# A change to a kernel

A Trainium2 kernel in Tile for eight cores. Each change is traced through the code before it is run; then its result is given, and at the end why.

## The inputs

From the reference program:

~~~python
D_MODEL = 1024
BATCH = 1
SEQ = 256
DEPTH = 1
CHUNK = 64
N_ATTN_HEADS = 8
HEAD_DIM = 64
D_ATTN = N_ATTN_HEADS * HEAD_DIM
LEFT_CHUNKS = 8
BAND = (LEFT_CHUNKS + 1) * CHUNK
REL_MAX = 128
REL_MIN = -(CHUNK - 1)
N_REL = REL_MAX - REL_MIN + 1
D_CONV = D_MODEL - D_ATTN
CONV_WIDTH = 31
D_MIX = D_ATTN + D_CONV
D_IN_COLS = 3 * D_ATTN + 2 * D_CONV
N_EXPERTS = 32
TOP_K = 4
D_EXPERT = D_MODEL
SWIGLU_ALPHA = 1.702
SWIGLU_LIMIT = 7.0
RMS_EPS = 1e-5
LN_EPS = 1e-5
kernel_name = "hymba_conformer_chunkattn_moe_block"
_drawn_inputs = setup_float32
def setup_float32(seed: int = 0) -> dict:
    key = jax.random.key(0)
    ks = jax.random.split(key, 20)
    f32 = jnp.float32
    L = DEPTH
    def nrm(k, shape, scale):
        return scale * jax.random.normal(k, shape, f32)
    return {
        "x": nrm(ks[0], (BATCH, SEQ, D_MODEL), 1.0),
        "norm_mix_g": 1.0 + nrm(ks[1], (L, D_MODEL), 0.02),
        "w_in": nrm(ks[2], (L, D_MODEL, D_IN_COLS), D_MODEL ** -0.5),
        "conv_dw_w": nrm(ks[3], (L, CONV_WIDTH, D_CONV), CONV_WIDTH ** -0.5),
        "conv_dw_b": nrm(ks[4], (L, D_CONV), 0.02),
        "conv_ln_g": 1.0 + nrm(ks[5], (L, D_CONV), 0.02),
        "conv_ln_b": nrm(ks[6], (L, D_CONV), 0.02),
        "rel_bias": nrm(ks[7], (L, N_ATTN_HEADS, N_REL), 0.1),
        "w_out": nrm(ks[8], (L, D_MIX, D_MODEL), D_MIX ** -0.5),
        "norm_ffn_g": 1.0 + nrm(ks[9], (L, D_MODEL), 0.02),
        "router_w": nrm(ks[10], (L, D_MODEL, N_EXPERTS), D_MODEL ** -0.5),
        "router_b": nrm(ks[11], (L, N_EXPERTS), 0.01),
        "exp_w_gate": nrm(ks[12], (L, N_EXPERTS, D_MODEL, D_EXPERT), D_MODEL ** -0.5),
        "exp_b_gate": nrm(ks[13], (L, N_EXPERTS, D_EXPERT), 0.02),
        "exp_w_up": nrm(ks[14], (L, N_EXPERTS, D_MODEL, D_EXPERT), D_MODEL ** -0.5),
        "exp_b_up": nrm(ks[15], (L, N_EXPERTS, D_EXPERT), 0.02),
        "exp_w_down": nrm(ks[16], (L, N_EXPERTS, D_EXPERT, D_MODEL), D_EXPERT ** -0.5),
        "exp_b_down": nrm(ks[17], (L, N_EXPERTS, D_MODEL), 0.02),
        "norm_final_g": 1.0 + nrm(ks[18], (D_MODEL,), 0.02),
    }
def setup_float32(seed=0):
    import zlib
    import numpy as np
    out = dict(_drawn_inputs(seed))
    spreads = {}
    factors = {'exp_b_gate': 6.565, 'exp_b_up': 8.0, 'exp_b_down': 6.317, 'norm_final_g': 2.904}
    for name, (base, spread) in spreads.items():
        noise = np.random.default_rng([zlib.crc32(name.encode()), seed]).standard_normal(out[name].shape)
        drawn = base * np.exp(spread * noise) if base else spread * noise
        out[name] = __import__('jax').numpy.asarray(drawn.astype(out[name].dtype))
    for name, factor in factors.items():
        out[name] = (out[name] * factor).astype(out[name].dtype)
    return out
def setup_inputs():
    return {k: jnp.asarray(v).astype(jnp.bfloat16) for k, v in setup_float32(0).items()}
~~~

## The kernel

This version passes the check below. Parts that the changes do not touch are left out, as marked.

~~~python
import concourse.bass as bass
import concourse.tile as tile
from concourse import mybir
ACT = mybir.ActivationFunctionType
OP = mybir.AluOpType
AX = mybir.AxisListType
BF = mybir.dt.bfloat16
F32 = mybir.dt.float32
F16 = mybir.dt.float16
GROUPS = [list(range(8))]
ALL = ("core_a", "core_b", "hbm")
CAP = 64
NE = 4
LIM = 7.0
def input_shard_spec():
    return {
        "w_in": (None, None, ALL),
        "conv_dw_w": (None, None, ALL),
        "conv_dw_b": (None, ALL),
        "conv_ln_g": (None, ALL),
        "conv_ln_b": (None, ALL),
        "rel_bias": (None, ALL, None),
        "exp_w_gate": (None, ALL, None, None),
        "exp_b_gate": (None, ALL, None),
        "exp_w_up": (None, ALL, None, None),
        "exp_b_up": (None, ALL, None),
        "exp_w_down": (None, ALL, None, None),
        "exp_b_down": (None, ALL, None),
    }
def kernel(tc: tile.TileContext, ins: dict, outs: list) -> None:
    nc = tc.nc
    out = outs[0]
    pe, dve, act, pool, sp = nc.tensor, nc.vector, nc.scalar, nc.gpsimd, nc.sync
    from contextlib import ExitStack
    with ExitStack() as stack:
        cst = stack.enter_context(tc.sbuf_pool(name="cst", bufs=1))
        wrk = stack.enter_context(tc.sbuf_pool(name="wrk", bufs=1))
        c4 = stack.enter_context(tc.sbuf_pool(name="c4", bufs=5))
        wp = stack.enter_context(tc.sbuf_pool(name="wp", bufs=8))
        ps = stack.enter_context(tc.psum_pool(name="ps", bufs=1))
        dr = stack.enter_context(tc.tile_pool(name="dr", bufs=1, space=bass.MemoryType.DRAM))
        def bank(k, dt=F32, name=None):
            return ps.tile([128, 512 if dt == F32 else 1024], dt, tag=f"b{k}", name=name or f"bank{k}")
        def big(name, dt=BF):
            return c4.tile([128, 2112], dt, tag="c4", name=name)
        seq = tc.keep_in_program_order
        neghalf = cst.tile([128, 2], F32, name="neghalf")
        dve.memset(neghalf[:], -0.5)
        warm = cst.tile([128, 1], F32, name="warm")
# ... lines 50 to 52 left out
        for t in range(2):
            sp.dma_start(out=xt[:, t, :], in_=ins["x"][0, t * 128:(t + 1) * 128, :])
        onesb = cst.tile([128, 128], BF, name="onesb")
        dve.memset(onesb[:], 1.0)
        pid = nc.partition_id()
        w_in = ins["w_in"][0].rearrange("(k p) c -> p k c", p=128)
        wi = wrk.tile([128, 8, 320], BF, tag="p5", name="wi")
        for i in range(4):
            sp.dma_start(out=wi[:, 2 * i:2 * i + 2, :], in_=w_in[:, 2 * i:2 * i + 2, :])
        wo = wrk.tile([128, 1024], BF, tag="p2d", name="wo")
        gm = wrk.tile([8, 128], BF, name="gm")
        cw = wrk.tile([32, 2, 64], BF, name="cw")
        Ed = dr.tile([1, 512], BF, name="Ed")
        Bm = wrk.tile([128, 256], BF, tag="Bm", name="Bm")
        rb_ = ins["rel_bias"][0, 0:1, :]
        def toeplitz(src, off, rows, cols):
            return bass.AP(src.tensor, src.offset + off, [[1, rows], [1, cols]])
        row = wrk.tile([1, 2432], BF, tag="row", name="row")
        R_FG, R_NG, R_LG, R_LB, R_RB, R_CB = 0, 1024, 2048, 2112, 2176, 2208
        ident = cst.tile([128, 128], BF, name="ident")
        identh = cst.tile([128, 128], F16, name="identh")
        identf = cst.tile([128, 128], F32, name="identf")
        pool.affine_select(out=identh[:], in_=onesb[:], compare_op=OP.is_equal, fill=0.0, base=0, pattern=[[-1, 128]], channel_multiplier=1)
        eps = cst.tile([128, 1], F32, name="eps")
        dve.memset(eps[:], 1e-5)
        dve.memset(cw[:], 0.0)
        pool.dma_start(out=gm[:], in_=ins["norm_mix_g"][0:1, :].rearrange("o (k p) -> (o k) p", p=128))
        pool.dma_start(out=cw[0:31, 0, :], in_=ins["conv_dw_w"][0])
        pool.dma_start(out=cw[1:32, 1, :], in_=ins["conv_dw_w"][0])
        dve.tensor_copy(out=ident[:], in_=identh[:])
        bg = wrk.tile([128, 128], BF, name="bg")
        bu = wrk.tile([128, 128], BF, name="bu")
        dve.memset(bg[:], 0.0)
        dve.memset(bu[:], 0.0)
        flip = cst.tile([128, 128], BF, name="flip")
        pool.affine_select(out=flip[:], in_=onesb[:], compare_op=OP.is_equal, fill=0.0, base=-127, pattern=[[1, 128]], channel_multiplier=1)
        bdn = wrk.tile([NE, 1024], BF, tag="p2e", name="bdn")
        hc = wrk.tile([128, 288], F16, name="hc")
        dve.memset(hc[:, 0:32], 0.0)
        def late_loads():
            yield lambda: sp.dma_start(out=Ed[0:1, 64:256], in_=ins["rel_bias"][0, 0:1, :])
            yield lambda: sp.dma_start(out=Ed[0:1, 0:64], in_=ins["rel_bias"][0, 0:1, 0:64])
            yield lambda: sp.dma_start(out=Ed[0:1, 256:384].unsqueeze(2), in_=ins["rel_bias"][0, 0:1, 191:192].unsqueeze(1).to_broadcast([1, 128, 1]))
            yield lambda: sp.dma_start(out=wo[0:64, :], in_=ins["w_out"][0, bass.ds(pid * 64, 64), :])
            yield lambda: sp.dma_start(out=row[0:1, R_CB:R_CB + 64], in_=ins["conv_dw_b"][0:1, :])
            yield lambda: sp.dma_start(out=Bm[:], in_=toeplitz(Ed[0:1, 0:384], 0, 128, 256))
            yield lambda: sp.dma_start(out=row[0:1, R_LG:R_LG + 64], in_=ins["conv_ln_g"][0:1, :])
            yield lambda: sp.dma_start(out=row[0:1, R_LB:R_LB + 64], in_=ins["conv_ln_b"][0:1, :])
            yield lambda: sp.dma_start(out=wo[64:128, :], in_=ins["w_out"][0, bass.ds(pid * 64 + 512, 64), :])
            yield lambda: sp.dma_start(out=bdn[:], in_=ins["exp_b_down"][0])
            yield lambda: sp.dma_start(out=bg[0:32, :], in_=ins["exp_b_gate"][0].rearrange("e (f p) -> (e f) p", p=128))
            yield lambda: sp.dma_start(out=bu[0:32, :], in_=ins["exp_b_up"][0].rearrange("e (f p) -> (e f) p", p=128))
        W = {}
        stream = []
        late = late_loads()
        def load_w(kind, e):
            t = wp.tile([128, 8, 1024], BF, tag="w", name=f"w_{kind}{e}")
            src = ins[{"g": "exp_w_gate", "u": "exp_w_up", "d": "exp_w_down"}[kind]][0, e]
            src = src.rearrange("(k p) f -> p k f", p=128)
            if (kind, e) == ("d", 3):
                cuts = [(slice(0, 8), slice(i * 256, (i + 1) * 256)) for i in range(3)]
                cuts += [(slice(a, b), slice(768, 1024)) for a, b in ((0, 4), (4, 6), (6, 8))]
            else:
                cuts = [(slice(i, i + 1), slice(0, 1024)) for i in range(8)]
            for ks, fs in cuts:
                d = sp.dma_start(out=t[:, ks, fs], in_=src[:, ks, fs])
                back = 4
                if len(stream) >= back:
                    tc.add_manual_dep(d.ins, stream[-back].ins.name, mybir.DependencyInfo(mybir.DependencyClass.Sync, mybir.DependencyReason.DATA), reason="pace the stream")
                stream.append(d)
                nxt = next(late, None)
                if nxt:
                    nxt()
            W[kind, e] = t
        ORDER = [(kind, e) for e in range(NE) for kind in "gu"] + [("d", e) for e in range(NE)]
        for kind, e in ORDER:
            load_w(kind, e)
        def heat(k, n):
            pj = bank(k, name="heat")
            for _ in range(n):
                seq(pe.matmul(pj[:, 0:512], lhsT=onesb[:], rhs=onesb[:].unsqueeze(1).to_broadcast([128, 4, 128]), start=True, stop=True))
        heat(7, 13)
        ss = wrk.tile([128, 4], F32, name="ss")
        junk = wrk.tile([128, 1024], BF, tag="p2a", name="junk")
        junk2 = wrk.tile([128, 1024], BF, tag="p2b", name="junk2")
# ... lines 138 to 141 left out
        ms = wrk.tile([128, 2], F32, name="ms")
        dve.tensor_tensor(out=ms[:], in0=ss[:, 0:2], in1=ss[:, 2:4], op=OP.add)
        dve.tensor_scalar(out=ms[:], in0=ms[:], scalar1=1.0 / 1024, scalar2=1e-5, op0=OP.mult, op1=OP.add)
        rs = wrk.tile([128, 2], F32, name="rs")
        seq(pool.tensor_tensor(out=rs[:], in0=ms[:], in1=neghalf[:], op=OP.pow))
        xs_ = big("xs", F16)
        xs = xs_[:, 0:2048].rearrange("p (t f) -> p t f", t=2)
        for h in range(2):
            for t in range(2):
                sl = slice(h * 512, (h + 1) * 512)
                seq(dve.tensor_scalar(out=xs[:, t, sl], in0=xt[:, t, sl], scalar1=rs[:, t:t + 1], scalar2=None, op0=OP.mult))
        seq(dve.tensor_copy(out=identf[:], in_=identh[:]))
        rwb = wrk.tile([128, 4, 64], BF, name="rwb")
        seq(pool.dma_start(out=row[0:1, R_FG:R_FG + 1024], in_=ins["norm_ffn_g"][0:1, :]))
        seq(pool.dma_start(out=row[0:1, R_NG:R_NG + 1024], in_=ins["norm_final_g"].rearrange("(o f) -> o f", o=1)))
        seq(pool.dma_start(out=row[0:1, R_RB:R_RB + 32], in_=ins["router_b"][0:1, :]))
        seq(pool.dma_start(out=rwb[:], in_=ins["router_w"][0].rearrange("(j m h) e -> m j (h e)", j=4, h=2)))
        utri = cst.tile([128, 128], BF, name="utri")
        pool.affine_select(out=utri[:], in_=onesb[:], compare_op=OP.is_gt, fill=0.0, base=0, pattern=[[1, 128]], channel_multiplier=-1)
        iotac = cst.tile([128, CAP], F32, name="iotac")
        pool.iota(iotac[:], pattern=[[1, CAP]], base=1, channel_multiplier=0, allow_small_or_imprecise_dtypes=True)
        pg = bank(6, BF)
        pe.transpose(pg[:, 0:8], gm[:], ident[0:8, 0:8])
        gT = wrk.tile([128, 8], F32, name="gT")
        act.copy(out=gT[:], in_=pg[:, 0:8])
        pw = bank(5, BF)
        pe.transpose(pw[:, 0:32], cw[:].rearrange("k s c -> k (s c)"), ident[0:32, 0:32])
        cwT = wrk.tile([128, 32], BF, name="cwT")
        act.mul(out=cwT[:], in_=pw[:, 0:32], mul=0.5)
        snd = big("snd", F16)
        pool.memset(snd[0:64, 0:2048], 0.0)
        hT = big("hT", F16)[:, 0:2048].rearrange("p (k n) -> p k n", k=8)
        for k in range(8):
# ... lines 175 to 182 left out
        for i, (c0, n) in enumerate(((0, 128), (128, 128), (256, 64))):
# ... lines 184 to 198 left out
        with tc.collective(replica_groups=GROUPS, shared_outs=[rcv[0:64, 0:2048]], sems=1, stream="sp") as cc:
# ... lines 200 to 202 left out
        id64 = wrk.tile([128, 64], BF, name="id64")
        with nc.allow_low_precision(reason="0/1 entries"):
            seq(dve.tensor_reduce(out=id64[:], in_=ident[:].rearrange("p (s c) -> p c s", s=2), axis=AX.X, op=OP.add))
        D = wrk.tile([128, 16, 64], BF, tag="p2c", name="D")
        seq(dve.tensor_tensor(out=D[:], in0=id64[:].unsqueeze(1).to_broadcast([128, 16, 64]),
                              in1=cwT[:].rearrange("p (u s) -> p u s", s=2)[:, :, 0:1].to_broadcast([128, 16, 64]), op=OP.mult))
        sel16 = wrk.tile([128, 16], BF, name="sel16")
        selT = wrk.tile([128, 2, 32], BF, name="selT")
        G32 = wrk.tile([128, 32], F32, name="G32")
        G = cst.tile([128, 4, 32], F32, name="G")
# ... lines 213 to 215 left out
        selown = wrk.tile([128, 2, 32], BF, name="selown")
# ... lines 217 to 221 left out
        seq(dve.tensor_reduce(out=G32[:], in_=identf[:].rearrange("p (j i) -> p i j", i=32), axis=AX.X, op=OP.add))
        pool.tensor_copy(out=G[:], in_=G32[:].unsqueeze(1).to_broadcast([128, 4, 32]))
        s32 = wrk.tile([32, 4], F32, name="s32")
        seq(dve.tensor_reduce(out=s32[:], in_=identf[0:32, 0:32].rearrange("p (r k) -> p k r", k=4), axis=AX.X, op=OP.add))
        seq(dve.tensor_scalar(out=s32[:], in0=s32[:], scalar1=1.0 / 512, scalar2=None, op0=OP.mult))
        selCB = wrk.tile([128, 2, 32], BF, name="selCB")
        with nc.allow_low_precision(reason="0/1 entries"):
            seq(dve.tensor_reduce(out=selCB[:], in_=ident[:].rearrange("p (s c i) -> p c i s", s=2, c=2), axis=AX.X, op=OP.add))
        def strip(i, lo=0, n=256):
            return rcv[0:64, bass.ds((pid + 8 * i) // 5 * 256 + lo, n)]
        pb = bank(0)
        for lo, n, src in ((0, 64, R_CB), (64, 64, R_LG), (128, 64, R_LB), (192, 32, R_RB)):
            pe.matmul(pb[:, lo:lo + n], lhsT=onesb[0:1, :], rhs=row[0:1, src:src + n], start=True, stop=True)
        qT = wrk.tile([64, 256], F16, tag="qT", name="qT")
        kT = wrk.tile([64, 256], F16, tag="kT", name="kT")
        seq(act.mul(out=qT[:], in_=strip(0), mul=0.125))
        seq(dve.tensor_copy(out=kT[:], in_=strip(1)))
        th = wrk.tile([64, 256], F32, tag="k1a", name="th")
        seq(act.activation(out=th[:], in_=strip(4), func=ACT.Tanh, scale=0.5))
        dve.scalar_tensor_tensor(out=hc[0:64, 30:286], in0=th[:], scalar=1.0, in1=strip(3), op0=OP.add, op1=OP.mult)
        dve.scalar_tensor_tensor(out=hc[64:128, 31:287], in0=th[:], scalar=1.0, in1=strip(3), op0=OP.add, op1=OP.mult)
        v = wrk.tile([128, 2, 64], F16, name="v")
# ... lines 244 to 253 left out
        nmx = wrk.tile([128, 2], F32, name="nmx")
        sm = wrk.tile([128, 2], F32, name="sm")
        P = wrk.tile([128, 384], F16, name="P")
        rsm = wrk.tile([128, 2], F32, name="rsm")
# ... lines 258 to 265 left out
        cbb = wrk.tile([128, 224], F32, name="cbb")
        act.copy(out=cbb[:, 0:64], in_=pb[:, 0:64])
        act.mul(out=cbb[:, 64:192], in_=pb[:, 64:192], mul=0.5)
        act.copy(out=cbb[:, 192:224], in_=pb[:, 192:224])
        def bc2(ap):
            return ap.unsqueeze(1).to_broadcast([128, 2, 64])
        cv = wrk.tile([128, 2, 64], F32, tag="cv", name="cv")
        dve.tensor_tensor(out=cv[:], in0=pcv[:, 0:128].rearrange("p (t c) -> p t c", t=2), in1=bc2(cbb[:, 0:64]), op=OP.add)
        cs = wrk.tile([128, 4], F32, name="cs")
        cq = wrk.tile([128, 2, 64], F32, tag="cq", name="cq")
        seq(dve.tensor_reduce(out=cs[:, 0:2], in_=cv[:], axis=AX.X, op=OP.add))
        seq(dve.tensor_tensor(out=cq[:], in0=cv[:], in1=cv[:], op=OP.mult))
        seq(dve.tensor_reduce(out=cs[:, 2:4], in_=cq[:], axis=AX.X, op=OP.add))
        pst = bank(6)
        seq(pe.transpose(pst[0:4, 0:128], cs[:], identf[:]))
        st = wrk.tile([4, 128], F32, name="st")
        seq(dve.tensor_copy(out=st[:], in_=pst[0:4, 0:128]))
        sta = wrk.tile([32, 128], F32, name="sta")
# ... lines 284 to 286 left out
        mix = wrk.tile([128, 2, 128], F16, name="mix")
# ... lines 288 to 290 left out
        PT = wrk.tile([128, 384], F16, name="PT")
        seq(dve.tensor_copy(out=PT[:], in_=ppt[:, 0:384]))
        seq(dve.reciprocal(out=rsm[:], in_=sm[:]))
# ... lines 294 to 299 left out
        gb = wrk.tile([128, 2, 64], F32, tag="gb", name="gb")
# ... lines 301 to 304 left out
        nmu = wrk.tile([128, 2], F32, name="nmu")
        dve.tensor_scalar(out=nmu[:], in0=pst2[:, 0:2], scalar1=-1.0, scalar2=None, op0=OP.mult)
        var = wrk.tile([128, 2], F32, name="var")
        seq(dve.tensor_tensor(out=var[:], in0=pst2[:, 0:2], in1=nmu[:], op=OP.mult))
        seq(dve.tensor_tensor(out=var[:], in0=var[:], in1=pst2[:, 2:4], op=OP.add))
        seq(dve.tensor_scalar(out=var[:], in0=var[:], scalar1=0.0, scalar2=1e-5, op0=OP.max, op1=OP.add))
        lrs = wrk.tile([128, 2], F32, name="lrs")
        seq(pool.tensor_tensor(out=lrs[:], in0=var[:], in1=neghalf[:], op=OP.pow))
        z = wrk.tile([128, 2, 64], F32, name="z")
# ... lines 314 to 317 left out
        zt = wrk.tile([128, 2, 64], F32, tag="zt", name="zt")
# ... lines 319 to 325 left out
        gL = wrk.tile([128, 2, 256], F32, name="gL")
        act.copy(out=gL[:].rearrange("p i c -> p (i c)"), in_=pgl[:])
# ... lines 328 to 335 left out
        mixT = wrk.tile([128, 256], F16, name="mixT")
        act.copy(out=mixT[:], in_=pmt[:, 0:256])
# ... lines 338 to 347 left out
        rw = wrk.tile([128, 4, 2, 32], F32, tag="rw", name="rw")
# ... lines 349 to 353 left out
        tL = wrk.tile([128, 256], F32, tag="k1b", name="tL")
# ... lines 355 to 358 left out
        sq = wrk.tile([128, 256], F32, tag="sq", name="sq")
        s1x = wrk.tile([128, 1], F32, name="s1x")
        act.activation(out=sq[:], in_=px2[:, 0:256], func=ACT.Square, accum_out=s1x[:])
        tT = wrk.tile([128, 2, 4, 32], F32, tag="k1c", name="tT")
# ... lines 363 to 368 left out
        s2x = wrk.tile([128, 1], F32, name="s2x")
        dve.tensor_scalar(out=s2x[:], in0=psb[:, 0:1], scalar1=1.0 / 1024, scalar2=1e-5, op0=OP.mult, op1=OP.add)
        r2 = wrk.tile([128, 1], F32, name="r2")
        seq(pool.tensor_tensor(out=r2[:], in0=s2x[:], in1=neghalf[:, 0:1], op=OP.pow))
        lg = wrk.tile([32, 32], F32, name="lg")
        dve.scalar_tensor_tensor(out=lg[:], in0=plg[0:32, 0:32], scalar=r2[0:32, :], in1=cbb[0:32, 192:224], op0=OP.mult, op1=OP.add)
        call = wrk.tile([128, 2, 32], F32, name="call")
# ... lines 376 to 379 left out
        town = wrk.tile([32, 1024], BF, name="town")
        for j in range(4):
            sl = slice(32 * j, 32 * j + 32)
            if j % 2:
                act.activation(out=town[:, j * 256:(j + 1) * 256], in_=tL[sl, :], func=ACT.Copy, scale=r2[sl, :])
            else:
                dve.tensor_scalar(out=town[:, j * 256:(j + 1) * 256], in0=tL[sl, :], scalar1=r2[sl, :], scalar2=None, op0=OP.mult)
        tall = big("tall")[:, 0:2048].rearrange("p (t f) -> p t f", t=2)
# ... lines 388 to 391 left out
        xhi = wrk.tile([128, 256], BF, tag="qT", name="xhi")
        xhl = wrk.tile([128, 256], BF, tag="kT", name="xhl")
        act.copy(out=xhi[64:128, :], in_=px2[64:128, 0:256])
        act.copy(out=xhl[0:64, :], in_=xhi[64:128, :])
        dve.tensor_tensor(out=xhl[64:128, :], in0=px2[64:128, 0:256], in1=xhi[64:128, :], op=OP.subtract)
        gCB = [wrk.tile([32, 256], BF, tag=("gb", "zt")[i], name=f"gCB{i}") for i in range(2)]
        for i in range(2):
            act.copy(out=gCB[i][:], in_=gL[64 + 32 * i:96 + 32 * i, 1, :])
        heat(5, 6)
        mine = call[:, :, bass.ds(pid * NE, NE)]
        m8 = wrk.tile([128, 2, 8], F32, name="m8")
        mask = wrk.tile([128, 2, NE], BF, name="mask")
# ... lines 404 to 408 left out
        pe.matmul(ppos[:, 0:NE], lhsT=utri[:], rhs=mask[:, 0, :], start=True, stop=True)
        pe.matmul(ppos[:, NE:2 * NE], lhsT=utri[:], rhs=mask[:, 1, :], start=True, stop=False)
        pe.matmul(ppos[:, NE:2 * NE], lhsT=onesb[:], rhs=mask[:, 0, :], start=False, stop=True)
        for t in range(2):
            pe.matmul(ppos[0:1, 8:8 + NE], lhsT=onesb[:, 0:1], rhs=mask[:, t, :], start=(t == 0), stop=(t == 1))
        pos = wrk.tile([128, 2, NE], F32, name="pos")
        dve.scalar_tensor_tensor(out=pos[:], in0=ppos[:, 0:2 * NE].rearrange("p (t e) -> p t e", t=2), scalar=1.0, in1=mask[:], op0=OP.add, op1=OP.mult)
        cnt = wrk.tile([1, 8], mybir.dt.int32, name="cnt")
        act.copy(out=cnt[:, 0:NE], in_=ppos[0:1, 8:8 + NE])
        dve.tensor_reduce(out=cnt[:, NE:NE + 1], in_=ppos[0:1, 8:8 + NE], axis=AX.X, op=OP.max)
        S = wrk.tile([128, 2, NE, CAP], BF, name="S")
        for t in range(2):
            dve.tensor_tensor(out=S[:, t], in0=iotac[:].unsqueeze(1).to_broadcast([128, NE, CAP]),
                              in1=pos[:, t, :].unsqueeze(2).to_broadcast([128, NE, CAP]), op=OP.is_equal)
        nm = wrk.tile([128, 2], F32, name="nm")
        es = wrk.tile([128, 2], F32, name="es")
        ex4 = wrk.tile([128, 2, 4], F32, name="ex4")
        ex = wrk.tile([128, 2, NE], F32, name="ex")
        comb = wrk.tile([128, 2, NE], F32, name="comb")
        combh = wrk.tile([128, 2, NE], BF, name="combh")
# ... lines 429 to 437 left out
        for t in range(2):
            pe.transpose(pcb[0:NE, t * 128:(t + 1) * 128], combh[:, t, :], ident[:])
        cbT = wrk.tile([NE, 256], BF, name="cbT")
        act.mul(out=cbT[:], in_=pcb[0:NE, 0:256], mul=2.0)
        Sw = wrk.tile([128, 2, NE, 2, CAP], BF, tag="p2d", name="Sw")
        for t in range(2):
            for d in range(2):
                pool.tensor_tensor(out=Sw[:, t, :, d, :], in0=S[:, t], in1=combh[:, t, :].unsqueeze(2).to_broadcast([128, NE, CAP]), op=OP.mult)
        xe = big("xe")[:, 0:2048].rearrange("p (k n) -> p k n", k=8)
        for kk in range(4):
            pgt = bank(kk)
            for k2 in range(2):
                k = 2 * kk + k2
                for t in range(2):
                    pe.matmul(pgt[:, k2 * 256:(k2 + 1) * 256], lhsT=tall[:, t, k * 128:(k + 1) * 128],
                              rhs=S[:, t].rearrange("p e c -> p (e c)"), start=(t == 0), stop=(t == 1))
            (act.copy if kk % 2 else dve.tensor_copy)(out=xe[:, 2 * kk:2 * kk + 2, :].rearrange("p k n -> p (k n)"), in_=pgt[:])
        ohot = wrk.tile([128, 32, CAP], BF, tag="p5", name="ohot")
        pool.tensor_copy(out=ohot[:], in_=ident[:, 0:32].unsqueeze(2).to_broadcast([128, 32, CAP]))
        SwT = wrk.tile([128, NE, 256], BF, name="SwT")
        def build_swt(e):
            pw_ = bank(6, BF)
            for t in range(2):
                pe.transpose(pw_[:, t * 128:(t + 1) * 128], Sw[:, t, e].rearrange("p d c -> p (d c)"), ident[:])
            act.copy(out=SwT[:, e, :], in_=pw_[:, 0:256])
        hid = {}
        accA = accC = accB = None
        def gate_up(e):
            pgu = []
            for kind, brows, bk in (("g", bg, 4), ("u", bu, 5)):
                p = bank(bk, name=f"p{kind}")
                w = W[kind, e]
                for f in range(8):
                    o = p[:, f * CAP:(f + 1) * CAP]
                    pe.matmul(o, lhsT=brows[:], rhs=ohot[:, e * 8 + f, :], start=True, stop=False)
                    for k in range(8):
                        pe.matmul(o, lhsT=w[:, k, f * 128:(f + 1) * 128], rhs=xe[:, k, e * CAP:(e + 1) * CAP],
                                  start=False, stop=(k == 7))
                pgu.append(p)
            g = wrk.tile([128, 512], F32, tag="p2a", name="g")
            dve.tensor_scalar(out=g[:], in0=pgu[0][:], scalar1=LIM, scalar2=None, op0=OP.min)
            t_ = wrk.tile([128, 512], F32, tag="p2b", name="t")
            act.activation(out=t_[:], in_=g[:], func=ACT.Tanh, scale=0.851)
            u = wrk.tile([128, 512], F32, tag="p2c", name="u")
            dve.tensor_scalar(out=u[:], in0=pgu[1][:], scalar1=LIM, scalar2=-LIM, op0=OP.min, op1=OP.max)
            dve.scalar_tensor_tensor(out=u[:], in0=u[:], scalar=1.0, in1=g[:], op0=OP.add, op1=OP.mult)
            h = wrk.tile([128, 8, CAP], BF, tag=f"hid{e}", name="hid")
            dve.scalar_tensor_tensor(out=h[:].rearrange("p f c -> p (f c)"), in0=t_[:], scalar=1.0, in1=u[:], op0=OP.add, op1=OP.mult)
            hid[e] = h
            if e == NE - 1:
                act.activation(out=warm[:], in_=t_[:, 0:1], func=ACT.Sqrt, scale=0.0, bias=eps[:])
        def down(e):
            py = bank(5 if e % 2 == 0 else 4, name="py")
            w = W["d", e]
            for k in range(8):
                for h in range(2):
                    pe.matmul(py[64 * h:64 * h + 64, :], lhsT=hid[e][:, k, :], rhs=w[:, k, h * 512:(h + 1) * 512],
                              start=(k == 0), stop=(k == 7), tile_position=(0, 64 * h), skip_group_check=True)
                if 8 * e + k >= 16:
                    for h in range(1):
                        seq(pe.matmul(px2[:, 256:512], lhsT=onesb[:], rhs=w[:, k, h * 512:h * 512 + 256], start=False, stop=True, skip_group_check=True))
            y = wrk.tile([128, 512], BF, tag=f"y{e % 2}", name="y")
            dve.tensor_copy(out=y[:, 0:256], in_=py[:, 0:256])
            act.copy(out=y[:, 256:512], in_=py[:, 256:512])
            return y
        def combine(e, y):
            for t in range(2):
                ts = slice(t * 128, (t + 1) * 128)
                seq(pe.matmul(accA[t][:], lhsT=SwT[0:64, e, ts], rhs=y[0:64, :], start=False, stop=False, skip_group_check=True))
                pe.matmul(accC[:, t * 256:(t + 1) * 256], lhsT=SwT[64:128, e, ts], rhs=y[64:128, 0:256], start=False, stop=False, skip_group_check=True)
                pe.matmul(accB[t][:, 0:256], lhsT=SwT[64:128, e, ts], rhs=y[64:128, 256:512], start=False, stop=False, skip_group_check=True)
        parts = [big("partA")[:, 0:1024].rearrange("p (t f) -> p t f", t=2),
                 wrk.tile([128, 2, 256], BF, tag="rw", name="partC")[:], wrk.tile([128, 2, 256], BF, name="partB")[:]]
        yz = [wrk.tile([128, 256], BF, name=f"yz{i}") for i in range(2)]
        for i in range(2):
            pool.memset(yz[i][:], 0.0)
        hidS = wrk.tile([128, 2, 256], BF, name="hidS")
        def scatter_hidden():
            e = NE - 1
            ph = bank(5, BF)
            for k in range(2):
                pe.transpose(ph[0:64, k * 128:(k + 1) * 128], hid[e][:, 6 + k, :], ident[:])
            hT3 = wrk.tile([64, 256], BF, tag="k1a", name="hT3")
            dve.tensor_copy(out=hT3[:], in_=ph[0:64, 0:256])
            pq = bank(5)
            for k in range(2):
                pe.matmul(pq[:, k * 256:(k + 1) * 256], lhsT=hT3[:, k * 128:(k + 1) * 128], rhs=SwT[0:64, e, :], start=True, stop=True)
            dve.tensor_copy(out=hidS[:].rearrange("p k n -> p (k n)"), in_=pq[:])
        def down_q(q, k0=0, k1=8):
            e = NE - 1
            w = W["d", e]
            if k0 == 0:
                pyq[:] = [bank(b, name="pyq") for b in ((0, 1) if q == 3 else (5, 4))]
            for k in range(k0, k1):
                for h in range(2):
                    c0 = q * 256 + h * 128
                    mm = pe.matmul(pyq[h][64 * h:64 * h + 64, 0:128], lhsT=hid[e][:, k, :], rhs=w[:, k, c0:c0 + 128],
                                   start=(k == 0), stop=(k == (5 if q == 3 else 7)), tile_position=(0, 64 * h), skip_group_check=True)
                    if k == k0:
                        seq(mm)
        def evac_q(q):
            y = yz[q % 2]
            seq(dve.tensor_copy(out=y[0:64, 0:128], in_=pyq[0][0:64, 0:128]))
            seq(act.copy(out=y[64:128, 128:256], in_=pyq[1][64:128, 0:128]))
        pyq = []
        def direct():
            for k in range(2):
                for t in range(2):
                    seq(pe.matmul(accB[t][:, 0:256], lhsT=hidS[:, k, t * 128:(t + 1) * 128], rhs=W["d", NE - 1][:, 6 + k, 768:1024],
                                  start=False, stop=True, skip_group_check=True))
        def acc_of(q, t):
            return accA[t][:, q * 256:(q + 1) * 256] if q < 2 else accC[:, t * 256:(t + 1) * 256] if q == 2 else accB[t][:, 0:256]
        def combine_q(q):
            for t in range(2):
                seq(pe.matmul(acc_of(q, t), lhsT=SwT[:, NE - 1, t * 128:(t + 1) * 128], rhs=yz[q % 2][:], start=False, stop=True, skip_group_check=True))
        REST = 256 - CAP
        blocks = [(b, min(128, REST - b)) for b in range(0, REST, 128)]
        def overflow():
            iox = wrk.tile([128, REST], F32, tag="k1a", name="iox")
            pool.iota(iox[:], pattern=[[1, REST]], base=CAP + 1, channel_multiplier=0, allow_small_or_imprecise_dtypes=True)
            wx = {kind: wp.tile([128, 8, 1024], BF, tag="w", name=f"wx_{kind}") for kind in "gud"}
            S2 = wrk.tile([128, 2, REST], BF, tag="k1b", name="S2")
            S2T = wrk.tile([128, len(blocks), 256], BF, tag="k1c", name="S2T")
            xe2 = big("xe2")[:, 0:8 * REST].rearrange("p (k n) -> p k n", k=8)
            h2 = wrk.tile([128, 8, REST], BF, tag="row", name="h2")
            y2 = wrk.tile([128, len(blocks), 1024], BF, tag="p5", name="y2")
            g = wrk.tile([128, REST], F32, tag="p2b", name="g2")
            t_ = wrk.tile([128, REST], F32, tag="p2c", name="t2")
            u = wrk.tile([128, REST], F32, tag="p2d", name="u2")
            for e in range(NE):
                mycnt = nc.values_load(cnt[0:1, e:e + 1], engines=engines, min_val=0, max_val=256)
                with tc.If(mycnt > CAP):
                    for kind, name in (("g", "exp_w_gate"), ("u", "exp_w_up"), ("d", "exp_w_down")):
                        pool.dma_start(out=wx[kind][:], in_=ins[name][0, e].rearrange("(k p) f -> p k f", p=128))
                    for t in range(2):
                        dve.tensor_scalar(out=S2[:, t, :], in0=iox[:], scalar1=pos[:, t, e:e + 1], scalar2=None, op0=OP.is_equal)
                    for k in range(8):
                        px = bank(5)
                        for t in range(2):
                            pe.matmul(px[:, 0:REST], lhsT=tall[:, t, k * 128:(k + 1) * 128], rhs=S2[:, t, :], start=(t == 0), stop=(t == 1))
                        dve.tensor_copy(out=xe2[:, k, :], in_=px[:, 0:REST])
                    for t in range(2):
                        dve.tensor_scalar(out=S2[:, t, :], in0=S2[:, t, :], scalar1=comb[:, t, e:e + 1], scalar2=0.5, op0=OP.mult, op1=OP.mult)
                    for i, (b0, n) in enumerate(blocks):
                        pw_ = bank(5, BF)
                        for t in range(2):
                            pe.transpose(pw_[0:n, t * 128:(t + 1) * 128], S2[:, t, b0:b0 + n], ident[:])
                        act.copy(out=S2T[0:n, i, :], in_=pw_[0:n, 0:256])
                    for f in range(8):
                        pgu = []
                        for kind, brows, bk in (("g", bg, 4), ("u", bu, 5)):
                            p = bank(bk)
                            pe.matmul(p[:, 0:REST], lhsT=brows[:], rhs=ident[:, e * 8 + f:e * 8 + f + 1].to_broadcast([128, REST]), start=True, stop=False)
                            for k in range(8):
                                pe.matmul(p[:, 0:REST], lhsT=wx[kind][:, k, f * 128:(f + 1) * 128], rhs=xe2[:, k, :], start=False, stop=(k == 7))
                            pgu.append(p)
                        dve.tensor_scalar(out=g[:], in0=pgu[0][:, 0:REST], scalar1=LIM, scalar2=None, op0=OP.min)
                        act.activation(out=t_[:], in_=g[:], func=ACT.Tanh, scale=0.851)
                        dve.tensor_scalar(out=u[:], in0=pgu[1][:, 0:REST], scalar1=LIM, scalar2=-LIM, op0=OP.min, op1=OP.max)
                        dve.scalar_tensor_tensor(out=u[:], in0=u[:], scalar=1.0, in1=g[:], op0=OP.add, op1=OP.mult)
                        dve.scalar_tensor_tensor(out=h2[:, f, :], in0=t_[:], scalar=1.0, in1=u[:], op0=OP.add, op1=OP.mult)
                    for i, (b0, n) in enumerate(blocks):
                        for h in range(2):
                            py = bank(4)
                            for k in range(8):
                                pe.matmul(py[0:n, :], lhsT=h2[:, k, b0:b0 + n], rhs=wx["d"][:, k, h * 512:(h + 1) * 512], start=(k == 0), stop=(k == 7))
                            act.copy(out=y2[0:n, i, h * 512:(h + 1) * 512], in_=py[0:n, :])
                        for t in range(2):
                            sel = S2T[0:n, i, t * 128:(t + 1) * 128]
                            for o, c0, m in ((accA[t][:], 0, 512), (accC[:, t * 256:(t + 1) * 256], 512, 256), (accB[t][:, 0:256], 768, 256)):
                                pe.matmul(o, lhsT=sel, rhs=y2[0:n, i, c0:c0 + m], start=False, stop=False, skip_group_check=True)
            act.activation(out=warm[:], in_=eps[:], func=ACT.Sqrt)
        for e in range(NE):
            build_swt(e)
        for e in range(NE):
            gate_up(e)
        accA = [bank(0, name="accA0"), bank(1, name="accA1")]
        accC = bank(2, name="accC")
        accB = [bank(3, name="accB0"), bank(6, name="accB1")]
        for t in range(2):
            cl = cbT[:, t * 128:(t + 1) * 128]
            for o, c0, n, first in ((accA[t][:], 0, 512, True), (accC[:, t * 256:(t + 1) * 256], 512, 256, t == 0), (accB[t][:, 0:256], 768, 256, True)):
                seq(pe.matmul(o, lhsT=cl, rhs=bdn[:, c0:c0 + n], start=first, stop=False, skip_group_check=True))
        engines = [mybir.EngineType.PE, mybir.EngineType.DVE, mybir.EngineType.Activation, mybir.EngineType.Pool]
        fullest = nc.values_load(cnt[0:1, NE:NE + 1], engines=engines, min_val=0, max_val=256)
        with tc.If(fullest > CAP):
            overflow()
        y = down(0)
        scatter_hidden()
        for e in range(1, NE - 1):
            y2 = down(e)
            combine(e - 1, y)
            y = y2
        down_q(0)
# ... lines 632 to 637 left out
        for t in range(2):
            seq((act.copy if t else dve.tensor_copy)(out=parts[0][:, t, :], in_=accA[t][:]))
        down_q(2)
        evac_q(2)
# ... lines 642 to 644 left out
        evac_q(3)
        seq(act.copy(out=parts[1].rearrange("p t f -> p (t f)"), in_=accC[:]))
        direct()
        combine_q(3)
        for t in range(2):
            seq((act.copy if t else dve.tensor_copy)(out=parts[2][:, t, :], in_=accB[t][:, 0:256]))
        triggers = []
        def in_turn(tr):
            if triggers:
                tc.add_manual_dep(tr.ins, triggers[-1].ins.name, mybir.DependencyInfo(mybir.DependencyClass.NoSync, mybir.DependencyReason.DATA), reason="exchanges in turn")
            triggers.append(tr)
        recvs = [big("recvA")[:, 0:1024].rearrange("p (t f) -> p t f", t=2),
                 wrk.tile([128, 2, 256], BF, tag="k1b", name="recvC")[:], wrk.tile([128, 2, 256], BF, tag="k1c", name="recvB")[:]]
        ev = big("every")[:, 0:2048].rearrange("p (t f) -> p t f", t=2)
        rse = wrk.tile([128, 2, 1], F32, name="rse")
        s1 = wrk.tile([64, 3], F32, name="s1")
        sq3 = wrk.tile([64, 256], F32, tag="sq", name="sq3")
        x3g = [wrk.tile([64, 256], BF, tag="Bm", name="x3A"), wrk.tile([32, 256], BF, tag="cv", name="x3C"), wrk.tile([32, 256], BF, tag="cq", name="x3B")]
        def reduce_scatter(n):
            with tc.collective(replica_groups=GROUPS, shared_outs=[recvs[n]], sems=1, stream=f"rs{n}") as cc:
                inc = cc.remote_dma_broadcast_einops(recvs[n], parts[n], remote_sem=cc.sems[0], rearrange="R (S a) t f -> S (R a) t f")
                in_turn(cc.last_trigger)
                cc.wait_inc(cc.sems[0], inc, acquire=[recvs[n]])
        def add_up(pt, n):
            for t in range(2):
                for j in range(2 if n == 0 else 1):
                    seq(pe.matmul(pt[32 * j:32 * j + 32, 0:256], lhsT=selT[:, t, :], rhs=recvs[n][:, t, j * 256:(j + 1) * 256],
                                  start=False, stop=(t == 1), tile_position=(0, 32 * j), skip_group_check=True))
        def gather(n):
            j0, nj = ((0, 2), (2, 1), (3, 1))[n]
            evh = ev[:, :, j0 * 256:(j0 + nj) * 256]
            with tc.collective(replica_groups=GROUPS, shared_outs=[evh], sems=1, stream=f"ag{n}") as cc:
                inc = 0
                for j in range(nj):
                    inc += cc.remote_dma_broadcast_einops(ev[:, :, (j0 + j) * 256:(j0 + j + 1) * 256], x3g[n][32 * j:32 * j + 32, :], remote_sem=cc.sems[0],
                                                          repeat="R (t a) f -> S (R a) t f", sizes={"t": 2})
                    in_turn(cc.last_trigger)
                cc.wait_inc(cc.sems[0], inc, acquire=[evh])
        pss = bank(1, name="pss")
        ms3 = wrk.tile([32, 2], F32, name="ms3")
        std = wrk.tile([32, 1], F32, name="std")
        rst = wrk.tile([32, 1], F32, name="rst")
# ... lines 687 to 689 left out
        seq(dve.tensor_tensor(out=x3g[0][:], in0=px2[0:64, 0:256], in1=gL[0:64, 1, :], op=OP.mult))
        seq(act.activation(out=sq3[:], in_=px2[0:64, 0:256], func=ACT.Square, accum_out=s1[:, 0:1]))
        gather(0)
        pxC, pxB = bank(5, name="pxC"), bank(4, name="pxB")
        for i, p in enumerate((pxC, pxB)):
            seq(pe.matmul(p[0:32, 0:256], lhsT=selCB[:, i, :], rhs=xhl[:], start=True, stop=False, skip_group_check=True))
        pxB2 = bank(0, name="pxB2")
        seq(pe.matmul(pxB2[0:32, 0:256], lhsT=selCB[:, 1, :], rhs=xhl[:], start=True, stop=False, skip_group_check=True))
        add_up(pxC, 1)
        seq(act.activation(out=sq3[0:32, :], in_=pxC[0:32, 0:256], func=ACT.Square, accum_out=s1[0:32, 1:2]))
        seq(pe.matmul(pss[0:32, 0:1], lhsT=G[0:64, 0, :], rhs=s1[:, 0:1], start=True, stop=True))
        seq(dve.tensor_scalar(out=ms3[:, 0:1], in0=pss[0:32, 0:1], scalar1=1.0 / 1024, scalar2=1e-5, op0=OP.mult, op1=OP.add))
        seq(dve.scalar_tensor_tensor(out=ms3[:, 1:2], in0=s1[0:32, 1:2], scalar=1.0 / 1024, in1=ms3[:, 0:1], op0=OP.mult, op1=OP.add))
        seq(dve.tensor_tensor(out=x3g[1][:], in0=pxC[0:32, 0:256], in1=gCB[0][:], op=OP.mult))
# ... lines 704 to 706 left out
        seq(act.activation(out=sq3[0:32, :], in_=pxB[0:32, 0:256], func=ACT.Square, accum_out=s1[0:32, 2:3]))
        seq(dve.tensor_tensor(out=x3g[2][:], in0=pxB2[0:32, 0:256], in1=gCB[1][:], op=OP.mult))
        gather(2)
        seq(act.activation(out=std[:], in_=s1[0:32, 2:3], func=ACT.Sqrt, scale=1.0 / 1024, bias=ms3[:, 1:2]))
        seq(dve.reciprocal(out=rst[:], in_=std[:]))
# ... lines 712 to 715 left out
        fin = [wrk.tile([128, 1024], BF, tag=f"p2{chr(97 + t)}", name=f"fin{t}") for t in range(2)]
# ... lines 717 to 722 left out
~~~

## The check

Each version is built for the chip and then run in the instruction-level simulator with its race detector on. The run must end, and the outputs must be finite and agree with the reference within bounds. A version can fail by a data race, a semaphore race, a deadlock, NaN or inf, wrong values, a read of memory that it has not written, or a refusal by the build. The simulator fills memory that was never written with NaN and refuses most reads of bytes that still belong to an earlier tile. Tile gives a tile its slot at its first write; tiles of one tag take their slots in the order in which the code first writes them, while other ready work may be reordered; a deadlock over slots is found when the kernel is built.

## Change 1, to the kernel above

~~~diff
--- before.py
+++ after.py
@@ -80,13 +80,9 @@
         pool.dma_start(out=cw[0:31, 0, :], in_=ins["conv_dw_w"][0])
         pool.dma_start(out=cw[1:32, 1, :], in_=ins["conv_dw_w"][0])
         dve.tensor_copy(out=ident[:], in_=identh[:])
-        bg = wrk.tile([128, 128], BF, name="bg")
-        bu = wrk.tile([128, 128], BF, name="bu")
-        dve.memset(bg[:], 0.0)
-        dve.memset(bu[:], 0.0)
         flip = cst.tile([128, 128], BF, name="flip")
         pool.affine_select(out=flip[:], in_=onesb[:], compare_op=OP.is_equal, fill=0.0, base=-127, pattern=[[1, 128]], channel_multiplier=1)
-        bdn = wrk.tile([NE, 1024], BF, tag="p2e", name="bdn")
+        ball = wrk.tile([3 * NE, 1024], BF, tag="p2e", name="ball")
         hc = wrk.tile([128, 288], F16, name="hc")
         dve.memset(hc[:, 0:32], 0.0)
         def late_loads():
@@ -99,9 +95,9 @@
             yield lambda: sp.dma_start(out=row[0:1, R_LG:R_LG + 64], in_=ins["conv_ln_g"][0:1, :])
             yield lambda: sp.dma_start(out=row[0:1, R_LB:R_LB + 64], in_=ins["conv_ln_b"][0:1, :])
             yield lambda: sp.dma_start(out=wo[64:128, :], in_=ins["w_out"][0, bass.ds(pid * 64 + 512, 64), :])
-            yield lambda: sp.dma_start(out=bdn[:], in_=ins["exp_b_down"][0])
-            yield lambda: sp.dma_start(out=bg[0:32, :], in_=ins["exp_b_gate"][0].rearrange("e (f p) -> (e f) p", p=128))
-            yield lambda: sp.dma_start(out=bu[0:32, :], in_=ins["exp_b_up"][0].rearrange("e (f p) -> (e f) p", p=128))
+            yield lambda: sp.dma_start(out=ball[0:NE, :], in_=ins["exp_b_down"][0])
+            yield lambda: sp.dma_start(out=ball[NE:2 * NE, :], in_=ins["exp_b_gate"][0])
+            yield lambda: sp.dma_start(out=ball[2 * NE:3 * NE, :], in_=ins["exp_b_up"][0])
         W = {}
         stream = []
         late = late_loads()
@@ -452,27 +448,29 @@
                     pe.matmul(pgt[:, k2 * 256:(k2 + 1) * 256], lhsT=tall[:, t, k * 128:(k + 1) * 128],
                               rhs=S[:, t].rearrange("p e c -> p (e c)"), start=(t == 0), stop=(t == 1))
             (act.copy if kk % 2 else dve.tensor_copy)(out=xe[:, 2 * kk:2 * kk + 2, :].rearrange("p k n -> p (k n)"), in_=pgt[:])
-        ohot = wrk.tile([128, 32, CAP], BF, tag="p5", name="ohot")
-        pool.tensor_copy(out=ohot[:], in_=ident[:, 0:32].unsqueeze(2).to_broadcast([128, 32, CAP]))
         SwT = wrk.tile([128, NE, 256], BF, name="SwT")
         def build_swt(e):
             pw_ = bank(6, BF)
             for t in range(2):
                 pe.transpose(pw_[:, t * 128:(t + 1) * 128], Sw[:, t, e].rearrange("p d c -> p (d c)"), ident[:])
             act.copy(out=SwT[:, e, :], in_=pw_[:, 0:256])
-        hid = {}
+        hid, hn = {}, {}
         accA = accC = accB = None
         def gate_up(e):
             pgu = []
-            for kind, brows, bk in (("g", bg, 4), ("u", bu, 5)):
-                p = bank(bk, name=f"p{kind}")
+            for i, kind in enumerate("gu"):
+                p = bank((4, 0)[e % 2] + i, name=f"p{kind}")
                 w = W[kind, e]
-                for f in range(8):
-                    o = p[:, f * CAP:(f + 1) * CAP]
-                    pe.matmul(o, lhsT=brows[:], rhs=ohot[:, e * 8 + f, :], start=True, stop=False)
-                    for k in range(8):
-                        pe.matmul(o, lhsT=w[:, k, f * 128:(f + 1) * 128], rhs=xe[:, k, e * CAP:(e + 1) * CAP],
-                                  start=False, stop=(k == 7))
+                r = NE * (i + 1) + e
+                for k in range(-1, 8):
+                    for h in range(2):
+                        fs = slice(h * 512, (h + 1) * 512)
+                        if k < 0:
+                            lhsT, rhs = ident[0:3 * NE, r:r + 1].to_broadcast([3 * NE, CAP]), ball[:, fs]
+                        else:
+                            lhsT, rhs = xe[:, k, e * CAP:(e + 1) * CAP], w[:, k, fs]
+                        pe.matmul(p[64 * h:64 * h + 64, :], lhsT=lhsT, rhs=rhs, start=(k < 0), stop=(k == 7),
+                                  tile_position=(0, 64 * h), skip_group_check=True)
                 pgu.append(p)
             g = wrk.tile([128, 512], F32, tag="p2a", name="g")
             dve.tensor_scalar(out=g[:], in0=pgu[0][:], scalar1=LIM, scalar2=None, op0=OP.min)
@@ -481,11 +479,18 @@
             u = wrk.tile([128, 512], F32, tag="p2c", name="u")
             dve.tensor_scalar(out=u[:], in0=pgu[1][:], scalar1=LIM, scalar2=-LIM, op0=OP.min, op1=OP.max)
             dve.scalar_tensor_tensor(out=u[:], in0=u[:], scalar=1.0, in1=g[:], op0=OP.add, op1=OP.mult)
-            h = wrk.tile([128, 8, CAP], BF, tag=f"hid{e}", name="hid")
-            dve.scalar_tensor_tensor(out=h[:].rearrange("p f c -> p (f c)"), in0=t_[:], scalar=1.0, in1=u[:], op0=OP.add, op1=OP.mult)
-            hid[e] = h
+            h = wrk.tile([128, 512], BF, tag=f"hn{e % 2}", name="hn")
+            dve.scalar_tensor_tensor(out=h[:], in0=t_[:], scalar=1.0, in1=u[:], op0=OP.add, op1=OP.mult)
+            hn[e] = h
             if e == NE - 1:
                 act.activation(out=warm[:], in_=t_[:, 0:1], func=ACT.Sqrt, scale=0.0, bias=eps[:])
+        def turn(e):
+            ph = bank(6, BF)
+            for q in range(4):
+                pe.transpose(ph[:, q * 128:(q + 1) * 128], hn[e][:, q * 128:(q + 1) * 128], ident[:])
+            hd = wrk.tile([128, 2, 4, CAP], BF, tag=f"hid{e}", name="hid")
+            act.copy(out=hd[:].rearrange("p h q c -> p q h c"), in_=ph[:, 0:512].rearrange("p (q h c) -> p q h c", q=4, h=2))
+            hid[e] = hd[:].rearrange("p h q c -> p (h q) c")
         def down(e):
             py = bank(5 if e % 2 == 0 else 4, name="py")
             w = W["d", e]
@@ -514,14 +519,9 @@
         hidS = wrk.tile([128, 2, 256], BF, name="hidS")
         def scatter_hidden():
             e = NE - 1
-            ph = bank(5, BF)
-            for k in range(2):
-                pe.transpose(ph[0:64, k * 128:(k + 1) * 128], hid[e][:, 6 + k, :], ident[:])
-            hT3 = wrk.tile([64, 256], BF, tag="k1a", name="hT3")
-            dve.tensor_copy(out=hT3[:], in_=ph[0:64, 0:256])
             pq = bank(5)
             for k in range(2):
-                pe.matmul(pq[:, k * 256:(k + 1) * 256], lhsT=hT3[:, k * 128:(k + 1) * 128], rhs=SwT[0:64, e, :], start=True, stop=True)
+                pe.matmul(pq[:, k * 256:(k + 1) * 256], lhsT=hn[e][64:128, 256 + k * 128:384 + k * 128], rhs=SwT[64:128, e, :], start=True, stop=True)
             dve.tensor_copy(out=hidS[:].rearrange("p k n -> p (k n)"), in_=pq[:])
         def down_q(q, k0=0, k1=8):
             e = NE - 1
@@ -585,9 +585,9 @@
                         act.copy(out=S2T[0:n, i, :], in_=pw_[0:n, 0:256])
                     for f in range(8):
                         pgu = []
-                        for kind, brows, bk in (("g", bg, 4), ("u", bu, 5)):
+                        for kind, r, bk in (("g", NE + e, 4), ("u", 2 * NE + e, 5)):
                             p = bank(bk)
-                            pe.matmul(p[:, 0:REST], lhsT=brows[:], rhs=ident[:, e * 8 + f:e * 8 + f + 1].to_broadcast([128, REST]), start=True, stop=False)
+                            pe.matmul(p[:, 0:REST], lhsT=ball[:, f * 128:(f + 1) * 128], rhs=ident[0:3 * NE, r:r + 1].to_broadcast([3 * NE, REST]), start=True, stop=False)
                             for k in range(8):
                                 pe.matmul(p[:, 0:REST], lhsT=wx[kind][:, k, f * 128:(f + 1) * 128], rhs=xe2[:, k, :], start=False, stop=(k == 7))
                             pgu.append(p)
@@ -611,17 +611,20 @@
             build_swt(e)
         for e in range(NE):
             gate_up(e)
+            if e:
+                turn(e - 1)
         accA = [bank(0, name="accA0"), bank(1, name="accA1")]
         accC = bank(2, name="accC")
         accB = [bank(3, name="accB0"), bank(6, name="accB1")]
         for t in range(2):
             cl = cbT[:, t * 128:(t + 1) * 128]
             for o, c0, n, first in ((accA[t][:], 0, 512, True), (accC[:, t * 256:(t + 1) * 256], 512, 256, t == 0), (accB[t][:, 0:256], 768, 256, True)):
-                seq(pe.matmul(o, lhsT=cl, rhs=bdn[:, c0:c0 + n], start=first, stop=False, skip_group_check=True))
+                seq(pe.matmul(o, lhsT=cl, rhs=ball[0:NE, c0:c0 + n], start=first, stop=False, skip_group_check=True))
         engines = [mybir.EngineType.PE, mybir.EngineType.DVE, mybir.EngineType.Activation, mybir.EngineType.Pool]
         fullest = nc.values_load(cnt[0:1, NE:NE + 1], engines=engines, min_val=0, max_val=256)
         with tc.If(fullest > CAP):
             overflow()
+        turn(NE - 1)
         y = down(0)
         scatter_hidden()
         for e in range(1, NE - 1):
~~~

### Trace

1. Hunks in order.
 - Constants: `bg`, `bu` and their zero memsets go; `bdn` [4,1024] becomes `ball` [12,1024], tag p2e.
 - Late loads: the three bias DMAs fill `ball` rows 0:4, 4:8 and 8:12. Their number stays 12.
 - `ohot` (tag p5) goes, and a dict `hn` is added.
 - `gate_up`: tokens become stationary and weights moving. PSUM banks are 4,5 for even e and 0,1 for odd e.
 - Hidden tile: `hn` [128,512], tags hn0/hn1. The new `turn(e)` transposes it through `bank(6, BF)` into `hid{e}`.
 - `scatter_hidden`: the transposes and `hT3` (tag k1a) go; `hn[3][64:128]` is read directly.
 - `overflow`: bias operand from `ball`.
 - Main sequence: `turn(e - 1)` runs inside the gate/up loop, `ball[0:NE]` seeds the accumulators, and `turn(NE - 1)` stands after the `tc.If`.

2. Is every row of `ball` written before it is read? The three DMAs cover 0:4, 4:8 and 8:12, four rows of 1024 each. `load_w` draws one late load per piece. There are 8 pieces for each of the first tiles, so all 12 are issued during the second weight tile. The matmul reads `ball[:, fs]`, rows 0 to 11, all written. No padding rows are read, so the removed zero memsets leave no hole.

3. Does the bias operand pick the right row? `r = NE * (i + 1) + e`: gate e=0 gives 4, gate e=3 gives 7, up e=0 gives 8, up e=3 gives 11. `ident[0:12, r:r+1]` is one at partition r alone, broadcast to 64 columns, so out[c, j] = ball[r, h*512+j]. Both operands start at partition 0 and contract over 12 rows. The broadcast stationary has column step 0, inside the step range that the Trainium skill's TensorE page gives even for fast weight load. Both operands are bf16 in SBUF.

4. Do the two halves keep separate accumulations? h=0 writes partitions 0:64 and h=1 writes 64:128 of one bank, both from row tile 0. The first `start` (k=-1) of h=1 comes after the first matmul of h=0. The Trainium skill's PSUM page states that the clear covers the bank by the quadrants written, here 0-1 and 2-3. The halves do not share a quadrant, so neither clears the other. Each runs k=-1 (start) to k=7 (stop): nine matmuls, 512 fp32 columns, exactly one bank.

5. Values through `turn`. After `gate_up`, `hn[64h+c, j]` holds hidden unit h*512+j of slot c. Transpose q puts unit h*512+q*128+j at ph[j, q*128+64h+c]. The copy views ph as p q h c and hd as p q h c over storage p h q c, so index h*4+q equals (h*512+q*128)/128, the block f that `down` pairs with `w[:, k]`. At q=3, h=1 this is f=7. Layout right.

6. `scatter_hidden`: the old code used f=6,7, units 768 to 1023. That is h=1, j=256 to 511, so `hn[3][64:128, 256:384]` and `[384:512]` are the same units. `SwT[64:128, e, :]` is the second copy, since `Sw` writes both d=0 and d=1 and the transpose sees (d c). Both operands start at partition 64. Agreed.

7. Slots of `hn`. hn0: e=0 then e=2; hn1: e=1 then e=3. `hn[2]` is first written in `gate_up(2)`; hn[0]'s only reader is `turn(0)`, issued after `gate_up(1)`. `hn[3]` follows `turn(1)`, issued after `gate_up(2)`. Both slots free in time. `hn[3]` is read later by `turn(3)` and `scatter_hidden`, with no later tile on hn1.

8. Banks of `gate_up`. e=0: 4,5; e=1: 0,1 after the `pgt` tiles there; e=2: 4,5 again after expert 0's clamps; e=3: 0,1. `accA` takes 0 and 1 afterwards, and its first write waits for expert 3's clamps on DVE. Those need nothing from `accA`. Closed.

9. Bank 6, tag b6, pool `ps` with `bufs=1`. From `build_swt` on, the printed order of first writes is: `build_swt(0..3)`, each released by its `act.copy`; then in the loop e=1 gives `turn(0)`, e=2 gives `turn(1)`, e=3 gives `turn(2)`, each released by its copy. Next comes `accB = [bank(3, name="accB0"), bank(6, name="accB1")]`, first written for t=1 by the seed matmul `seq(pe.matmul(o, lhsT=cl, rhs=ball[0:NE, c0:c0 + n], ...))`. Then, after the `tc.If`, `turn(NE - 1)` asks for `ph = bank(6, BF)` and writes it with `pe.transpose`.

10. Can that last `ph` obtain the slot? The one slot of b6 belongs to `accB1` since the seed, and it is released only after all accessors of `accB1`. These include `combine(0)` and `combine(1)`, `direct()` with `accB[t][:, 0:256]`, `combine_q(3)` through `acc_of(3, 1)`, and the copy into `parts[2]`. All stand after `turn(3)` in the code.

11. Could those accessors finish without `turn(3)`? `combine_q(3)` reads `yz[1]`, filled by `evac_q(3)` from `pyq`, which `down_q(3)` computes with `lhsT=hid[e][:, k, :]`, e=3. `hid[3]` exists only as the output of `turn(3)`'s `act.copy`. The call of `down_q(3)` lies in left-out lines, but the printed `evac_q(3)` needs its result. So `ph` waits for `accB1`'s release, the release waits for `combine_q(3)`, that waits for `hid[3]`, and `hid[3]` waits for `ph`.

12. Could scheduling put `ph` ahead of `accB1`? Tiles of one tag are first written in code order, and the seed precedes `turn(3)`. The seeds also cannot be deferred past `overflow()` and `combine`, which accumulate onto them. The dtype difference does not help, since both use tag b6. `accB1` does not become free between seed and first combine, because it is the same tile. The cycle closes on every schedule.

13. Remaining places. `overflow`'s bias lhsT `ball[:, f*128:(f+1)*128]` has 12 rows by 128, and its rhs is the one-hot column broadcast to 192 columns: shapes agree. Removing `hT3` leaves `iox` and `th` on k1a, which shortens that chain. Removing `ohot` leaves `wi` then `y2` on p5, equally harmless.

14. Weighing: steps 2 to 8 found arithmetic, layouts and operands in order. The one fault is the slot cycle on bank 6 in steps 9 to 12. It is certain and independent of data, and it is met at build time, before anything is simulated. The forecast is a deadlock over the slot of tag b6, with the last `turn` waiting on the accumulator `accB1`.

Verdict before the run: it deadlocks (chance of passing: 3 in 100).

### Result

The version deadlocked.

~~~text
concourse.bass_interp.DeadlockException: Deadlock detected!
Tile bank6_2259 (needed by I-2260, InstMatmult from kernel.py::490) is waiting for a slot of tag 'b6' of pool 'ps' (bufs=1); all of that tag's slots are held by accB1_972.
If the tiles on a line above must be live at the same time, raise bufs= for their tag or give some of them another tag.
Core 0, ins I-2261, InstMatmult from kernel.py::490 deadlocked waiting for instruction I-2260, InstMatmult from kernel.py::490 to start in instruction I-2261
Core 0, ins I-2262, InstMatmult from kernel.py::490 deadlocked waiting for instruction I-2260, InstMatmult from kernel.py::490 to start in instruction I-2262
Core 0, ins I-2265, InstTensorCopy from kernel.py::492 deadlocked waiting for instruction I-2261, InstMatmult from kernel.py::490 to complete in instruction I-2265
Core 0, ins I-2265, InstTensorCopy from kernel.py::492 deadlocked waiting for instruction I-2263, InstMatmult from kernel.py::490 to complete in instruction I-2265
Core 0, ins I-2265, InstTensorCopy from kernel.py::492 deadlocked waiting for instruction I-2262, InstMatmult 
~~~

## Trying a fix

Steps 9 to 12 found this fault: `bank6_2259` is the last `ph`, I-2260 its first transpose, and `accB1_972` holds the one b6 slot. That `ph` must be written before the seeds, so `turn(NE - 1)` belongs directly after the gate/up loop.

~~~diff
--- before.py
+++ after.py
@@ -614,4 +614,5 @@
             if e:
                 turn(e - 1)
+        turn(NE - 1)
         accA = [bank(0, name="accA0"), bank(1, name="accA1")]
         accC = bank(2, name="accC")
@@ -625,5 +626,4 @@
         with tc.If(fullest > CAP):
             overflow()
-        turn(NE - 1)
         y = down(0)
         scatter_hidden()
~~~

The last `ph` now precedes `accB1` on tag b6 and needs only `hn[3]`, which waits for nothing from the accumulators; its `act.copy` then frees the slot for the seed. No tile or byte is added, and `hid[3]` merely lives across the `tc.If`. What remains is a fault that the deadlock hid, in the unseen lines or in the first run of the new layouts, though steps 2 to 8 hold. Chance of passing: 87 in 100.

The patched version passed the check.

The pass confirms that the cycle on `b6` is gone and that the new layouts give right values in the simulator; the patched version was not run on a chip. The patch cures the fault for the check. It gives up placing the last `turn` after the `tc.If`, so the `accB1` seed waits for its copy. "must be written before the seeds" is too strong, since bank 5 is free after the `tc.If`; "needs only `hn[3]`" omits `ident` and the release by `turn(2)`.

## Why change 1 failed

The deciding rules are that first writes of one tag follow code order, from the check's text, and that a slot is released after all accessors of its tile, which is Tile's own rule. `turn(0)` to `turn(2)` are safe because they precede `accB1`'s first write. Before the change `gate_up` wrote `hid` directly, and the late transposes of `scatter_hidden` used `bank(5, BF)`.

On a chip. The build stops while the instructions are being ordered, so no program exists and nothing reaches a chip.

The trace in hindsight. The forecast was right, and by the true cause; steps 9 to 11 decide it.

Step 2 is false in "all 12 are issued during the second weight tile": one late load goes with each piece, so eight go with the first tile and the last four, the three `ball` loads among them, with the second. Its conclusion about `ball` stands.

Step 11 rests partly on the left-out call of `down_q(3)`, as it says. The first run settles that cycle. It does not test the layout findings of steps 3 to 6; the patched version keeps all of that code, banks included, and passed with it.

To carry over. When a change adds a tile on a tag with one slot, such as a scratch PSUM tile, check whether any access to a tile of that tag that is first written before it depends, directly or through other work, on the new tile's result.
